# A change to a kernel

A Trainium2 kernel in raw Bass. Each change is traced through the code before it is run; then its result is given, and at the end why.

## The inputs

From the reference program:

~~~python
D_MODEL = 1024
BATCH = 1
SEQ = 512
DEPTH = 2
GDN_HEADS = 8
GDN_HEAD_DIM = 64
GDN_WIDTH = GDN_HEADS * GDN_HEAD_DIM
GDN_CONV = 4
GDN_CHUNK = 64
MLA_HEADS = 8
MLA_Q_RANK = 256
MLA_KV_RANK = 128
MLA_NOPE = 64
MLA_ROPE = 32
MLA_QK = MLA_NOPE + MLA_ROPE
MLA_V = 64
MLA_WIDTH = MLA_HEADS * MLA_V
ROPE_THETA = 10000.0
Q_BLOCK = 128
NEG_INF = -1e30
IN_SPLITS = (GDN_WIDTH, GDN_WIDTH, GDN_WIDTH, GDN_WIDTH, GDN_HEADS, GDN_HEADS, MLA_Q_RANK, MLA_KV_RANK, MLA_ROPE)
IN_COLS = sum(IN_SPLITS)
MIX_WIDTH = GDN_WIDTH + MLA_WIDTH
RWKV_HEADS = 16
RWKV_HEAD_DIM = 64
DECAY_LORA = 64
AAA_LORA = 64
GATE_LORA = 160
RWKV_GN_EPS = 64e-5
D_FF = 4 * D_MODEL
EPS = 1e-6
kernel_name = "hybrid_gdn_mla_rwkv7_adaln"
~~~

The reference program's inputs, by name, type and shape:

~~~text
x: float32 [1, 512, 1024]
c: float32 [1, 1024]
positions: int32 [1, 512]
w_mod: float32 [2, 1024, 6144]
b_mod: float32 [2, 6144]
w_in0: float32 [1, 1024, 2480]
gdn_conv_w: float32 [1, 4, 1536]
gdn_a_log: float32 [1, 8]
gdn_dt_bias: float32 [1, 8]
gdn_norm_gain: float32 [1, 64]
mla_q_norm_gain: float32 [1, 256]
mla_kv_norm_gain: float32 [1, 128]
mla_w_uq: float32 [1, 256, 768]
mla_w_ukv: float32 [1, 128, 1024]
mla_q_head_gain: float32 [1, 96]
mla_k_head_gain: float32 [1, 96]
w_out0: float32 [1, 1024, 1024]
rwkv_mu: float32 [1, 6, 1024]
rwkv_w_r: float32 [1, 1024, 1024]
rwkv_w_k: float32 [1, 1024, 1024]
rwkv_w_v: float32 [1, 1024, 1024]
rwkv_w_o: float32 [1, 1024, 1024]
rwkv_w0: float32 [1, 1024]
rwkv_w1: float32 [1, 1024, 64]
rwkv_w2: float32 [1, 64, 1024]
rwkv_a0: float32 [1, 1024]
rwkv_a1: float32 [1, 1024, 64]
rwkv_a2: float32 [1, 64, 1024]
rwkv_g1: float32 [1, 1024, 160]
rwkv_g2: float32 [1, 160, 1024]
rwkv_k_k: float32 [1, 1024]
rwkv_k_a: float32 [1, 1024]
rwkv_r_k: float32 [1, 16, 64]
rwkv_ln_gain: float32 [1, 1024]
rwkv_ln_bias: float32 [1, 1024]
w_up: float32 [2, 1024, 4096]
w_down: float32 [2, 4096, 1024]
~~~

## The kernel

This version passes the check below. Parts that the changes do not touch are left out, as marked.

~~~python
import itertools
from contextlib import ExitStack
import concourse.bass as bass
from concourse import mybir
F32 = mybir.dt.float32
I32 = mybir.dt.int32
ALU = mybir.AluOpType
ACT = mybir.ActivationFunctionType
AX = mybir.AxisListType
P = 128
S = 512
D = 1024
KT = D // P
TT = S // P
C = 64
# ... lines 16 to 21 left out
HALVES = (slice(0, C), slice(C, P))
# ... lines 23 to 31 left out
GROUPS = ((0, (0, 2)), (1, (1,)), (2, (3,)))
# ... lines 33 to 51 left out
DONE = {p: n + 1 for n, p in enumerate(ORDER)}
# ... lines 53 to 69 left out
def build(nc, I, out):
    with ExitStack() as ctx:
        def sb(name, shape, dt=F32):
            return ctx.enter_context(nc.sbuf_tensor(name, shape, dt))
        def sem(name):
            return ctx.enter_context(nc.semaphore(name))
        PS = ctx.enter_context(nc.psum_tensor("PS", [P, 8, S], F32))
        cst = sb("cst", [P, NCONST])
# ... lines 78 to 101 left out
        def side(a, c, flipped):
            return HALVES[a ^ (c & 1 if flipped else 0)]
        xT = sb("xT", [P, KT, S])
        hT = sb("hT", [P, KT, S])
        bmodT = sb("bmodT", [P, 96])
        t1T = sb("t1T", [P, T1_ROWS])
        t2T = sb("t2T", [P, T2_ROWS])
        modT = sb("modT", [P, 48])
        cond = sb("cond", [P, KT])
        cond_t = sb("cond_t", [P, 2, KT])
        sq = sb("sq", [P, 2, S])
        rs = sb("rs", [P, 2, S])
        ones1 = sb("ones1", [P, 1])
        ARENA = 40160
        arena = sb("arena", [P, ARENA])
        cursor = [0]
        def region(*shape):
# ... lines 119 to 121 left out
            a = arena[:, cursor[0]:cursor[0] + n]
# ... lines 123 to 129 left out
        xtok = region(TT, D)
# ... lines 131 to 138 left out
        mix0 = region(KT, S)
        pw = region(4, KT, P)
        EARLY_AT = cursor[0]
# ... lines 142 to 161 left out
        Grow, Brow = (arena[:, at:at + GDN_PAIRS * S].rearrange("p (a b) -> p a b", a=GDN_PAIRS)
# ... lines 163 to 178 left out
        xv = mix0
        xx = arena[:, EARLY_AT:EARLY_AT + KT * S].rearrange("p (k s) -> p k s", k=KT)
        lw1 = arena[:, FT * S:FT * S + KT * 288].rearrange("p (k f) -> p k f", k=KT)
        lwx = arena[:, FT * S + KT * 288:FT * S + KT * 544].rearrange("p (k f) -> p k f", k=KT)
        cursor[0] = KT * S
        assert cursor[0] + 7 * S <= EARLY_AT - S
        dq, dkv = mix0[:, 4:6], mix0[:, 6]
        sqk = [mix0[:, 7], arena[:, EARLY_AT - S:EARLY_AT]]
        tabq, tabk, kz = tokens(Vs[0]), tokens(Vs[1]), tokens(dgate)
        def place(at, *shape):
            keep, cursor[0] = cursor[0], at
            x = region(*shape)
            cursor[0] = keep
            return x
        PREP_AT = EARLY_AT + 10848
        ukv = place(PREP_AT, D)
        lsq = place(PREP_AT + 1024, 3, S)
        lrs = place(PREP_AT + 2560, 2, S)
# ... lines 197 to 202 stand in the diff
        BTOK1_AT, LTS_AT = EARLY_AT + S, EARLY_AT + 3072
        kT = ([place(BTOK1_AT + h * S, S) for h in range(4)] + [place(LTS_AT + h * S, S) for h in range(2)]
              + [place(PREP_AT + 7680 + h * S, S) for h in range(2)])
        prob = [place(LTS_AT + 1024 + j * 1280, 1280) for j in range(2)]
        probT = [place(LTS_AT + 3584 + j * 1280, 1280) for j in range(2)]
        assert PREP_AT + 8704 <= BROW_AT + 4 * S
        wrings = [place(17408, 2, KT, 256), None]
        last_w = [place(at, KT, 256) for at in (33376, 35424, 0, 2048)]
        late_ring = [place(PAIR_END + j * 2048, KT, 256) for j in range(2)]
        macc3 = place(KT * S, D)
        cursor[0] = 0
        hid = region(FT, S)
        MLP_AT = cursor[0]
        ring1 = [region(KT, 256) for _ in range(2)]
        macc1 = region(5 * D)
        cursor[0] = 26624
        sring = [region(2, 2, 4 * P) for _ in range(2)]
        tbuf = [region(3, 4 * 256), hT.rearrange("p k s -> p (k s)")[:, 0:3 * 1024].rearrange("p (a b) -> p a b", a=3)]
        assert cursor[0] == 33792
        sbufs = [region(4, 4 * P) for _ in range(2)]
        sfirst = place(MLP_AT - 2048, 4, 4 * P)
# ... lines 224 to 240 left out
        w_landed = [sem("w0_landed"), sem("w1_landed")]
        w_used, tile_out, tile_taken = sem("w_used"), sem("tile_out"), sem("tile_taken")
# ... lines 243 to 262 left out
        x_out, p_out, ps_ready, q_out = sem("x_out"), sem("p_out"), sem("ps_ready"), sem("q_out")
        akv_out, akv_ready, u0_out, u0_ready, wt_out = (
            sem("akv_out"), sem("akv_ready"), sem("u0_out"), sem("u0_ready"), sem("wt_out"))
        dh_out, hs_ready, w_out, us_ready, y_out = (
            sem("dh_out"), sem("hs_ready"), sem("w_out"), sem("us_ready"), sem("y_out"))
        post_sq, post_ss, post_rs, mix_ready = sem("post_sq"), sem("post_ss"), sem("post_rs"), sem("mix_ready")
        hx_ready, tap_ready = sem("hx_ready"), sem("tap_ready")
        mla_landed, lat_out, lat_taken, lat_copied, lat_sq, lat_ln, lat_rs, lat_ready = (
            sem("mla_landed"), sem("lat_out"), sem("lat_taken"), sem("lat_copied"), sem("lat_sq"), sem("lat_ln"),
            sem("lat_rs"), sem("lat_ready"))
        ang_ready, trig_ready, wkr_ready, uqx_ready, kz_ready, v_out, v_copied = (
            sem("ang_ready"), sem("trig_ready"), sem("wkr_ready"), sem("uqx_ready"), sem("kz_ready"), sem("v_out"),
            sem("v_copied"))
        hq_out, hk_out, hq_sq, hk_sq, hqs_out, kss_out, q_taken, kn_taken = (
            sem("hq_out"), sem("hk_out"), sem("hq_sq"), sem("hk_sq"), sem("hqs_out"), sem("kss_out"),
# ... lines 278 to 285 stand in the diff
        cb_zeroed = sem("cb_zeroed")
        half_done, v_whole = sem("half_done"), sem("v_whole")
        class Steps:
            def __init__(self, eng, sem_):
                self.eng, self.sem, self.n, self.off = eng, sem_, 0, 0
            def __call__(self, ins):
                self.n += 1
                ins.then_inc(self.sem, 1)
                self.eng.wait_ge(self.sem, self.off + self.n)
            def tell(self, ins, sem_, value):
                ins.then_inc(sem_, 1)
                self.eng.wait_ge(sem_, value)
            def loop(self, count, steps, body):
                start = self.n
                with self.eng.Fori(0, count) as i:
                    self.off = i * steps
                    body(i)
                assert self.n - start == steps, f"the loop has {self.n - start} steps"
                self.off, self.n = 0, start + count * steps
        small8 = sb("small8", [16, 4])
        ssq, r4 = sb("ssq", [P, TT]), sb("r4", [P, TT])
        diag = rs[:, 1].rearrange("p (t s) -> p t s", t=TT)
# ... lines 308 to 314 stand in the diff
        TIL = {"o0": 0, "o1": 8}
        DOWN_TILES = (4, 0, 5, 1, 6, 2, 7, 3)
        def pair_of(u):
            layer, v = divmod(u, UNITS)
            return layer * 20 + (v if v < UP_UNITS else UP_UNITS + (v - UP_UNITS) // 4)
        def sums_of(u):
            return sfirst if u % UNITS == 0 else sbufs[u % 2]
        def t_set(u):
            layer, v = divmod(u, UNITS)
            return layer * 17 + max(0, v - UP_UNITS + 1)
        def t_buffer(u):
            return tbuf[0 if u % UNITS < UP_UNITS else u % 2]
        def quarter(u, z, t):
            v = u % UNITS
            cols = slice(t * 256, (t + 1) * 256)
            if v < UP_UNITS:
                return hT.rearrange("p (k z) s -> p z k s", z=2)[:, z, :, cols]
# ... lines 332 to 334 left out
        def prob_at(t):
            return {0: 0, 2: P, 1: 512, 3: 768}[t]
        def turn_at(kt):
            return {0: 0, 3: 512, 1: 640, 2: 1024}[kt]
        block = ctx.enter_context(nc.Block())
        @block.sync
        def _(sp):
# ... lines 342 to 345 left out
            def start_rows(ks):
                for k in ks:
# ... lines 348 to 369 left out
            for a, name in enumerate(("mla_q_head_gain", "mla_k_head_gain")):
# ... lines 371 to 388 left out
            def stream(name, wv, rows, wring):
# ... lines 390 to 392 left out
                with sp.Fori(0, n // per) as i:
                    for s in range(per):
                        sp.wait_ge(w_used, i * per + b + s + 1)
                        r, col = s % rows, s // rows
                        sp.dma_start(wring[:, s % 2],
                                     wv[:, r * KT:(r + 1) * KT, bass.ds(i * 512 + col * 256, 256)]
                                     ).then_inc(w_landed[s % 2], 16)
# ... lines 400 to 421 left out
            stream("o0", view(I["w_out0"][0]), 1, wrings[0])
            sp.wait_ge(score_out, 24)
# ... lines 424 to 437 left out
            for c in range(4):
                if c % 2 == 0:
                    sp.wait_ge(proj_out, 4 + 4 * GDN_PAIRS + 3 * RWKV_PAIRS - 1 + c // 2)
                sp.dma_start(last_w[c], view(I["rwkv_w_o"][0])[:, :, c * 256:(c + 1) * 256]).then_inc(w_landed[c // 2], 16)
            sp.wait_ge(mix_ready, GDN_PAIRS + RWKV_PAIRS)
            parts(1)
            for t in range(TT):
                sp.wait_ge(x_ready, KT + 2 * t + 2)
                sp.dma_start(out[0, t * P:(t + 1) * P, :], xout[:, t % 2]).then_inc(out_landed[t % 2], 16)
            for b in range(2):
                sp.wait_ge(out_landed[b], 16 * TT // 2)
        @block.tensor
        def _(pe):
            def mm(o, l, r, first=True, last=True):
                return pe.matmul(o, l, r, start=first, stop=last)
# ... lines 453 to 467 left out
            def first_mods(ks):
                for k in ks:
# ... lines 470 to 474 left out
            for k in range(KT):
                if k >= 4:
                    pe.wait_ge(x_ready, k - 3)
                for t in range(TT):
                    m = pe.transpose(PS[:, X_BANKS[k % 4], t * P:(t + 1) * P], xtok[:, t, k * P:(k + 1) * P], ident)
                m.then_inc(x_T, 1)
                if k == 3:
# ... lines 482 to 484 left out
                    for t in range(TT):
# ... lines 486 to 489 left out
            for j in range(4):
                m = mm(PS[:, 7, j:16:4], rs[:, 0, j * P:(j + 1) * P], ident[:, 0:P:32])
# ... lines 492 to 497 left out
            def norm_sum(idx):
                pe.wait_ge(sq_used, idx * (KT - 1))
                mm(PS[:, 7, :], ones, rs[:, 1]).then_inc(ss_out, 1)
            def gdn_opening(products):
# ... lines 502 to 505 left out
                for k in range(KT):
                    g = k % 4
                    m = mm(PS[g * 32:(g + 1) * 32, 0, :], gatew[:, k], hT[:, k], k < 4, k >= 4)
# ... lines 509 to 517 left out
                mm(PS[0:16, 0, :], cc("fold4"), rs[:, 0]).then_inc(rows_out, 1)
# ... lines 519 to 545 left out
            def quartered(k, pw_js, banks, srcs, first, last):
                out = []
                for a, h in enumerate(HALVES):
                    for hc in HALVES:
# ... lines 550 to 590 left out
            def head_sum(b, x):
                for h in HALVES:
                    m = mm(PS[h, b, :], blk[h, h], x[h])
                return m
            def decayed(n, rw):
                pe.wait_ge(r1_ready, n)
                pe.wait_ge(fm_ready, 12 + (n - GDN_PAIRS) * 3 if rw else n * 3)
                for j, k in enumerate((S2, S3) if rw else (kf,)):
                    m = products(wide(2 * j), chunks(k), R1.rearrange("p c a t -> p c (a t)"), False, rw)
                m.then_inc(a_out, 1)
            def outputs(n, rw):
# ... lines 602 to 604 left out
                for c in range(NCH):
                    apart = rw and c % 2 == 1
                    for h in HALVES:
                        o = bank(4)[h, c // 2 + 4 * (c % 2) if rw else c]
                        mm(o, Hs[h, c], chunks(query_k[k])[h, c], True, apart)
                        if not apart:
# ... lines 611 to 613 left out
                    if apart:
                        for a, h in enumerate(HALVES):
                            s, o = HALVES[1 - a], bank(5)[h, c // 2]
# ... lines 617 to 648 left out
            def walk_steps(n, rw):
                k = n % 2
                for c in range(NCH - 1):
# ... lines 652 to 660 left out
                    if rw:
                        for a in range(2):
                            s = side(a, c, rw)
                            mm(d[HALVES[a]], ktok[k][s, c], Vs[k][s, c], True, False)
                    for a in range(2):
                        s = side(a, c, rw)
                        m = mm(d[HALVES[a]], btok[k][s, c], U[s, c], not rw, True)
# ... lines 668 to 671 left out
                    for a, h in enumerate(HALVES):
# ... lines 673 to 754 left out
            def last_products(tiles, ks):
                for half in range(2):
                    if half in [t // 4 for t in tiles]:
                        pe.wait_ge(w_landed[half], 16 * (2 + 2))
                for k in ks:
                    for t in tiles:
# ... lines 761 to 763 left out
                        if k == KT - 1:
                            pe.wait_ge(tile_taken, 4 + 8)
                        m = mm(PS[:, LAST_BANKS[t], :], last_w[t // 2][:, k, t % 2 * P:(t % 2 + 1) * P], hT[:, k],
                               k == 0, k == KT - 1)
                        if k == KT - 1:
                            m.then_inc(tile_out, 1)
# ... lines 770 to 801 left out
            def gdn_sums(i):
# ... lines 803 to 809 left out
                if i == 0:
                    for c in range(NCH):
                        for a, h in enumerate(HALVES):
                            for j, (src, n) in enumerate(((rA, 8), (rB, 16))):
# ... lines 814 to 818 left out
            def spread_gates(pairs_):
                pe.wait_ge(lw1_landed, 16)
                pe.wait_ge(rows_done, 1)
                for p in pairs_:
                    if p == GDN_PAIRS - 1:
                        pe.wait_ge(gates_ready, 1)
                    for j, (src, n) in enumerate(((rA, 8), (rB, 16))):
                        m = mm(PS[:, 2 * (p % 3) + j, :], cc("headsel")[0:n, p * P:(p + 1) * P], src[0:n])
                    m.then_inc(rows_bc, 1)
            def latents(js):
                for j in js:
# ... lines 830 to 836 left out
                    for k in range(KT):
                        w = pw[:, 3, k, 0:C] if j == 3 else pw[:, j, k]
                        o = PS[C:P, 7, :] if j == 3 else PS[:, 6 + j % 2, :]
                        m = mm(o, w, hT[:, k], k == 0, k == KT - 1)
# ... lines 841 to 858 left out
            def latent_values(tokens):
# ... lines 860 to 863 left out
                for t in tokens:
                    if t == 1:
                        pe.wait_ge(lat_copied, 5)
                    if t >= 2:
                        pe.wait_ge(v_copied, t - 1)
# ... lines 869 to 871 left out
            def queries(h):
                qb = 3 if h % 2 else 6
                if h == 0:
                    pe.wait_ge(uqx_ready, 1)
                    pe.wait_ge(v_copied, 4)
# ... lines 877 to 890 left out
            def head_sums(h):
# ... lines 892 to 894 left out
                for n, t in enumerate(TILES):
# ... lines 896 to 915 left out
                    if h < last:
                        yield from keys(h + 1)
            pairs(GDN_PAIRS, 0, False, gdn_sums, [hT] * 4, gdn_opening,
                  lambda m: (lambda: latents((0, 1)), latent_sums, lambda: heads_of(0))[m - 1](),
                  lambda m: latent_values((0, 1)) if m == 2 else iter(()), heads_of(1))
            def scores(h):
                pe.wait_ge(k_ready, h + 1)
                if h >= 2:
                    pe.wait_ge(pT_ready, 3 * (h - 1))
                for g, tiles in GROUPS:
                    for t in tiles:
                        at = SCORE_AT[t]
                        mm(PS[:, SETS[h % 2][g], at:at + (t + 1) * P],
                           qT[h][:, t * P:(t + 1) * P], kT[h][:, 0:(t + 1) * P], True, False)
# ... lines 930 to 936 stand in the diff
                        for t in range(kt, TT):
                            m = pe.transpose(PS[:, SETS[h % 2][TURN_BANK[kt]], at:at + P],
                                             prob[h % 2][:, prob_at(t) + kt * P:prob_at(t) + (kt + 1) * P], ident)
# ... lines 940 to 953 stand in the diff
            pe.wait_ge(kn_taken, 7)
            pe.wait_ge(mod_ready, 2)
            scores(0)
            pe.wait_ge(q_taken, 8)
            pe.wait_ge(kn_taken, 8)
            pe.wait_ge(k_ln, 8)
            scores(1)
            for h in range(8):
                turn_prob(h)
                if h:
# ... lines 964 to 971 stand in the diff
                        pe.wait_ge(h_ready, ready + k + 1)
# ... lines 973 to 978 stand in the diff
                    slot = c % 2
# ... lines 980 to 985 stand in the diff
                for j, (acc, ready) in enumerate(after):
                    mod_sums(acc, KT, ready, 5 - j)
                    if j == 0:
                        norm_sum(idx)
            def unit(u):
                layer, v = divmod(u, UNITS)
                up, q, c = v < UP_UNITS, pair_of(u), (v - UP_UNITS) % 4
                first, last = up or c == 0, up or c == 3
                w = sring[u % 2].rearrange("p h z (k f) -> p h z k f", k=4)
                sums, t = sums_of(u).rearrange("p n (k f) -> p n k f", k=4), t_buffer(u)
                tq = t.rearrange("p n (k s) -> p n k s", k=4)
                operands = {P1: (w[:, 0, 0], quarter(u, 0, 0)), P2: (w[:, 0, 1], quarter(u, 1, 0)),
                            P4: (w[:, 1, 1], tq[:, 1]), P6: (sums[:, 1], tq[:, 0]), P7: (sums[:, 2], tq[:, 2]),
                            P5: (sums[:, 0], quarter(u, 0, 1)), P3: (sums[:, 3], quarter(u, 1, 1))}
# ... lines 1000 to 1018 left out
            stream("o0", mix0, wrings[0], 1, ((macc2[:, 8 * 256:], 2), (macc2[:, 4 * 256:], 2)))
# ... lines 1020 to 1030 left out
            for k in range(KT):
                pe.wait_ge(h_ready, 2 * KT + k + 1)
                for j in range(2):
                    m = mm(PS[:, j, :], lwx[:, k, j * P:(j + 1) * P], hT[:, k], k == 0, k == KT - 1)
            m.then_inc(lora_out, 1)
            for j, (a, m_) in enumerate(((128, P), (256, 32))):
# ... lines 1037 to 1040 left out
            def rwkv_sums(i):
                pe.wait_ge(lw_landed, i * 64 + 64)
                for hc in HALVES:
                    for b, h in enumerate(HALVES):
                        m = mm(PS[hc, 4 + b, :], lw[h, 0, hc], lora[h, 0])
                        if hc is HALVES[1]:
# ... lines 1047 to 1069 left out
            pe.wait_ge(tile_taken, 4 + 8 + 2)
# ... lines 1071 to 1077 left out
            for t in range(TT):
# ... lines 1079 to 1086 left out
        def _(dve):
            do = Steps(dve, vec)
            tt, ts, stt = dve.tensor_tensor, dve.tensor_scalar, dve.scalar_tensor_tensor
            dve.memset(ones1[:], 1.0).then_inc(tile_taken, 4)
            dve.wait_ge(tile_taken, 4)
# ... lines 1092 to 1101 left out
            do.tell(ts(cond_t[:, 0], PS[:, 0, 96:104], 0.5, None, ALU.mult), tabs_ready, 1)
# ... lines 1103 to 1106 left out
            for layer in range(2):
                for g in SCALE:
                    at = layer * 48 + g
                    do(ts(bmodT[:, at:at + KT], bmodT[:, at:at + KT], 1.0, None, ALU.add))
            def mod_columns(w, o, used, value):
                do(ts(o, w[:, 0], cond[:, 0:1], None, ALU.mult))
# ... lines 1113 to 1116 left out
            for t in range(TT):
                ins = ts(diag[:, t], ident, r4[:, t:t + 1], None, ALU.mult)
                if t < TT - 1:
                    do(ins)
                else:
                    do.tell(ins, diag_ready, 1)
            dve.wait_ge(rstd_ready, 1)
            for k in range(KT):
                dve.wait_ge(x_ready, k + 1)
                do.tell(tt(hT[:, k], xT[:, k], PS[:, 6, :], ALU.mult), hx_ready, k + 1)
# ... lines 1127 to 1133 left out
            def rope_turns():
                do(ts(angle, PS[C:P, 4, :], freq, None, ALU.mult))
                do(ts(turn, angle, 1.0 / TWO_PI, phase, ALU.mult, ALU.add))
                do(ts(turn, turn, MAGIC, None, ALU.add))
                do(ts(turn, turn, -MAGIC, None, ALU.add))
            def rope_angles():
                for const in (C1, C2, C3):
                    do(stt(angle, turn, -const, angle, ALU.mult, ALU.add))
                do(ts(angle, angle, shift, None, ALU.add))
                do(ts(angle, angle, 3.1415925, None, ALU.min))
                do.tell(ts(angle, angle, -3.1415925, None, ALU.max), ang_ready, 1)
# ... lines 1145 to 1148 left out
            def norm(idx):
                half = idx % 2
                dve.wait_ge(rstd_ready, idx + 1)
                for k in range(KT):
                    do.tell(stt(hT[:, k], xT[:, k], modT[:, SCALE[half] + k:SCALE[half] + k + 1],
                                rs[:, 0], ALU.mult, ALU.mult), hx_ready, idx * KT + k + 1)
# ... lines 1155 to 1159 left out
            def rest_steps(b, done=None):
                w, o = mwring2[b % 2], macc2[:, b * 256:(b + 1) * 256]
                dve.wait_ge(rest_landed[b % 2], 16 * (b // 2 + 1))
                do(ts(o, w[:, 0], cond[:, 0:1], None, ALU.mult))
# ... lines 1164 to 1170 left out
            def late_steps():
                for n in range(20, 24):
                    w, o = late_ring[n % 2], macc3[:, (n - 20) * 256:(n - 19) * 256]
                    dve.wait_ge(late_landed[n % 2], 16 * (n // 2 + 1))
                    do(ts(o, w[:, 0], cond[:, 0:1], None, ALU.mult))
# ... lines 1176 to 1188 left out
            do.tell(dve.tensor_copy(rs[:, 0], PS[:, 3, :]), mwsum_ready, 2)
            mod_finish(0, 0, 0, 16)
            for k in range(KT):
                do.tell(ts(hT[:, k], hT[:, k], modT[:, SCALE[0] + k:SCALE[0] + k + 1],
# ... lines 1193 to 1197 left out
            do(ts(hgains[QK:QK + HALF], hgains[QK:QK + HALF], -1.0, None, ALU.mult))
            rC = tmp[0:16]
            dve.wait_ge(rows_out, 1)
            do.tell(dve.tensor_copy(rs[:, 0], PS[:, 0, :]), rows_t, 2)
# ... lines 1202 to 1204 left out
            do(ts(t1T[:, T1["w0"]:T1["w0"] + 16], t1T[:, T1["w0"]:T1["w0"] + 16], 0.5, None, ALU.mult))
            do(ts(t2T[:, 0:48], t2T[:, 0:48], 0.5, None, ALU.mult))
            dve.wait_ge(rows_out, 2)
            do(ts(rA, PS[0:16, 0, :], small8[:, 0:1], None, ALU.add))
# ... lines 1209 to 1212 left out
            do(ts(rA, rA, 0.0, None, ALU.max))
            do(tt(rA, rA, rE, ALU.add))
            do(ts(rC, rA, small8[:, 2:3], -1.0, ALU.mult, ALU.mult))
            do(dve.tensor_tensor_scan(rA, reset[0:16, :], rC, 0.0, ALU.mult, ALU.add))
            do(ts(rB, rB, 0.5, 0.5, ALU.mult, ALU.add))
# ... lines 1218 to 1304 left out
            def gdn_prepare(i):
                n = i + 1
                z = zf[n % 3]
                for j, x in enumerate((qf, kf, vf)):
# ... lines 1309 to 1319 left out
                for j, (x, t) in enumerate(((qf, S1), (kf, S2), (vf, S3))):
# ... lines 1321 to 1338 left out
                do(ts(S1, S1, 0.0, None, ALU.min))
# ... lines 1340 to 1343 left out
                do.tell(tt(kf, kf, rs[:, 1], ALU.mult), fm_ready, i * 3 + 1)
                yield
                do(stt(qf, qf, float(C) ** -0.5, rs[:, 0], ALU.mult, ALU.mult))
# ... lines 1347 to 1361 left out
            def gdn_settle(i):
                yield
                yield
                if i == GDN_PAIRS - 1:
                    for h in range(4):
                        scaled(h)
                    row_scales(0)
                dve.wait_ge(post_rs, i + 1)
                do(tt(mix0[:, i], PS[:, 4, :], rs[:, 0], ALU.mult))
                do.tell(stt(mix0[:, i], mix0[:, i], t2T[:, 51:52], zf[(i + 1) % 3], ALU.mult, ALU.mult), mix_ready, i + 1)
            def latent_norms():
                dve.wait_ge(trig_ready, 1)
                do(ts(tabk[C:P], tabq[C:P], hgains[C:P, 1:2], None, ALU.mult))
                do(ts(tabq, tabq, hgains[:, 0:1], None, ALU.mult))
                yield
                dve.wait_ge(lat_copied, 4)
                do.tell(tt(kz[C:P], PS[C:P, 7, :], tabk[C:P], ALU.mult), kz_ready, 1)
                yield
                dve.wait_ge(lat_rs, 2)
# ... lines 1381 to 1386 stand in the diff
                do.tell(tt(qT[h], PS[:, 3 if h % 2 else 6, :], tabq, ALU.mult), q_taken, h + 1)
            def rotated_heads():
                for h in range(4):
                    yield from rest_steps(h, 1 if h == EARLY_BLOCKS - 1 else None)
                    rotated(h)
                    yield
            def scaled(h):
                dve.wait_ge(k_rs, h + 1)
                dve.wait_ge(pool_, 2 + h + 1)
                do.tell(tt(kT[h], kT[h], rk[:, h % 4], ALU.mult), k_ready, h + 1)
            def row_scales(g):
                dve.wait_ge(rq_exp, g + 1)
                do(ts(rqs[:, g * 16:(g + 1) * 16], rqt[:, g * 16:(g + 1) * 16], float(QK) ** -0.5, None, ALU.mult))
            nothing = lambda: iter(())
            pairs(GDN_PAIRS, 0, False, gdn_prepare, lambda i: None, gdn_settle,
                  lambda m: {2: latent_norms, 3: rotated_heads}.get(m, nothing)())
            rotated(4)
# ... lines 1404 to 1412 stand in the diff
                    b = SETS[h % 2][g]
                    for k, t in enumerate(tiles):
                        do(dve.tensor_reduce(mx[:, col + k:col + k + 1],
                                             PS[:, b, SCORE_AT[t]:SCORE_AT[t] + (t + 1) * P], AX.X, ALU.max))
# ... lines 1417 to 1448 stand in the diff
                        sq_used, (idx - 1) * (KT - 1) + k)
            def out_projection(name, idx, block, blocks):
                do(dve.tensor_copy(gate_cols[:], modT[:, GATE[0]:GATE[0] + KT]))
                at = 0
                for j in range(KT):
                    dve.wait_ge(tile_out, TIL[name] + j + 1)
                    do.tell(stt(xT[:, j], PS[:, LAST_BANKS[j] if idx == 3 else j % 4, :], gate_cols[:, j:j + 1], xT[:, j], ALU.mult, ALU.add),
                            tile_taken, TIL[name] + j + 5)
                    if j >= 2:
                        square_sum(idx, j - 1)
                    while at < len(blocks) and at * 6 < len(blocks) * (j + 1):
                        block(*blocks[at])
                        at += 1
                square_sum(idx, KT - 1)
# ... lines 1463 to 1488 left out
            def combine(u):
# ... lines 1490 to 1496 left out
                def to_x(tile_, t, value, last):
                    x = xT[:, tile_, t * 256:(t + 1) * 256]
                    ins = stt(x, value, gate_cols[:, tile_:tile_ + 1], x, ALU.mult, ALU.add)
                    if last:
                        do.tell(ins, x_done, layer * KT + DOWN_TILES.index(tile_) + 1)
                    else:
                        do(ins)
# ... lines 1504 to 1555 left out
            hooks = {v: [lambda n=n: late_block(n)] for n, v in enumerate(MOD_UNITS)}
# ... lines 1557 to 1559 left out
            for v, ks in ((25, (2, 3)), (29, (4, 5))):
                hooks[v] = [lambda k=k: square_sum(2, k) for k in ks]
# ... lines 1562 to 1564 left out
            for n, (a, j) in enumerate(((0, 1), (C, 4))):
# ... lines 1566 to 1571 left out
            def mixed(x, j, k, value):
                col = t1T[:, j * KT + k:j * KT + k + 1]
                do.tell(stt(x[:, k], xx[:, k], col, hT[:, k], ALU.mult, ALU.add), xmix_ready, value)
            def gate_part(j, r):
                dve.wait_ge(proj_vec, 12 + j - 1)
                do.tell(ts(lora[0:r, j], lora[0:r, j], 0.5, 0.5, ALU.mult, ALU.add), lora_ready, j + 6)
            dve.wait_ge(h_ready, 3 * KT)
            do(ts(xx[:, :, 0:1], hT[:, :, 0:1], -1.0, None, ALU.mult))
            for k in range(KT):
                do(tt(xx[:, k, 1:S], hT[:, k, 0:S - 1], hT[:, k, 1:S], ALU.subtract))
# ... lines 1582 to 1596 left out
            def rwkv_prepare(i):
# ... lines 1598 to 1600 left out
                do(ts(S1, S1, -0.5 * DECAY, -0.5 * DECAY, ALU.mult, ALU.add))
                do(ts(S2, S2, 0.5, 0.5, ALU.mult, ALU.add))
                yield
                do(ts(th, S2, -1.0, kac, ALU.add, ALU.mult))
# ... lines 1605 to 1617 left out
                do(tt(tmp, tmp, rs[:, 0], ALU.mult))
# ... lines 1619 to 1632 left out
                do.tell(ts(spare[:, 0:1], egC[n % 3][:, 0:1], 1.0, None, ALU.mult), r1_ready, n)
            def rwkv_centre(i):
                do.tell(tt(sq[:, 1], post, post, ALU.mult), post_sq, 4 + i * 2 + 2)
            def rwkv_settle(i):
                n = i + GDN_PAIRS + 1
                dve.wait_ge(post_rs, n)
                do(tt(post, post, rs[:, 1], ALU.mult))
                yield
                do(ts(post, post, t1T[:, T1["ln_g"] + i:T1["ln_g"] + i + 1], t1T[:, T1["ln_b"] + i:T1["ln_b"] + i + 1],
# ... lines 1642 to 1645 left out
                do.tell(tt(hT[:, i], post, zf[n % 3], ALU.mult), mix_ready, n)
# ... lines 1647 to 1656 left out
        def _(act):
# ... lines 1658 to 1663 left out
            for t in range(TT):
                do(fn(sq.rearrange("p a s -> p (a s)"), xtok[:, t], ACT.Square, accum_out=ssq[:, t:t + 1]))
            def rsqrt(o, ps, scale, eps, sem_, value):
                do(fn(o, ps, ACT.Ln, scale=scale, bias=eps))
                do.tell(fn(o, o, ACT.Exp, scale=-0.5), sem_, value)
            def squares(idx, first, last):
                for k in range(first, last):
# ... lines 1671 to 1673 left out
                    else:
                        act.wait_ge(tile_taken, 4 + (8 if idx == 3 else 0) + k + 1)
# ... lines 1676 to 1678 left out
            def norm(idx, done=0):
                if idx:
# ... lines 1681 to 1684 left out
                    rsqrt(rs[:, 0], PS[:, 7, :], 1.0 / D, eps6, rstd_ready, idx + 1)
                else:
                    rsqrt(r4[:], ssq[:], 1.0 / D, eps6, r4_ready, 1)
                    for k in range(KT):
                        act.wait_ge(x_T, k + 1)
                        do.tell(fn(xT[:, k], PS[:, X_BANKS[k % 4], :], ACT.Copy), x_ready, k + 1)
                    return
                for k in range(KT):
                    act.wait_ge(hx_ready, idx * KT + k + 1)
                    at = SHIFT[idx % 2] + k
                    do.tell(fn(hT[:, k], hT[:, k], ACT.Identity, bias=modT[:, at:at + 1]), h_ready, idx * KT + k + 1)
            norm(0)
            def gdn_opening():
# ... lines 1698 to 1701 left out
                do.tell(fn(rE, rE, ACT.Ln, bias=one[0:16]), rows_l, 1)
                do.tell(fn(rB, PS[0:16, 0, :], ACT.Tanh, scale=0.5), rows_l, 2)
# ... lines 1704 to 1708 left out
            def inverse_turns(n):
                for lv in range(2, LEVELS):
                    act.wait_ge(q_out, 5 * (n - 1) + lv - 1)
                    do.tell(fn(two(XTs), duo(3), ACT.Copy), xt_ready, 6 * (n - 1) + lv)
                    yield
            def first_half(m, base, rw, count, copies, prepare, settle, afterwards):
# ... lines 1715 to 1732 left out
                if 0 <= m + 1 < count and rw:
                    act.wait_ge(akv_out, n + 1 - GDN_PAIRS)
                    do.tell(fn(two(AKV), duo(1), ACT.Copy), akv_ready, n + 1)
            def second_half(m, base, rw, count, copies, square):
# ... lines 1737 to 1745 left out
                if levelled:
                    act.wait_ge(wt_out, n + 1)
                    do.tell(fn(two(WTs), two(bank(5)) if rw else duo(0), ACT.Copy), wts_ready, n + 1)
                if coming:
                    act.wait_ge(r1_ready, r)
                    do.tell(fn(chunks(query_k[k]), R1[:, :, 1] if rw else chunks(RT), ACT.Copy), query_ready, r)
                if levelled:
                    act.wait_ge(u0_out, n + 1)
                    do.tell(fn(two(U), duo(0 if rw else 2), ACT.Copy), u0_ready, n + 1)
                if coming:
                    if rw:
                        act.wait_ge(vs_out, r)
                        do.tell(fn(two(Vs[k]), duo(2), ACT.Copy), vs_ready, r - GDN_PAIRS)
                        act.wait_ge(ktok_out, r - GDN_PAIRS)
                        do.tell(fn(two(ktok[k]), duo(0), ACT.Copy), ktok_ready, r - GDN_PAIRS)
                    act.wait_ge(atok_out, r)
                    do.tell(fn(two(atok), two(bank(5)) if rw else duo(2), ACT.Copy), atok_ready, r)
                    act.wait_ge(btok_out, r)
                    do.tell(fn(two(btok[k]), duo(2) if rw else two(bank(0)), ACT.Copy), btok_ready, r)
                    act.wait_ge(at_out, 2 * r)
                    do.tell(fn(two(XTs), duo(0 if rw else 2), ACT.Copy), xt_ready, 6 * (r - 1) + 1)
# ... lines 1767 to 1781 left out
            def gdn_copy(pair_, j):
                act.wait_ge(proj_out, pair_ * 4 + (j | 1 if pair_ else j) + 5)
                do.tell(fn(cb[:, j, 3:3 + S], PS[:, 6 + j % 2, :], ACT.Copy), proj_act, pair_ * 5 + j + 1)
            def gdn_tap(pair_, j):
                at = j * 4 + pair_
                do.tell(fn((qf, kf, vf)[j], cb[:, j, 0:S], ACT.Copy, scale=t2T[:, at:at + 1]), tap_ready, pair_ * 3 + j + 1)
            def copy_gates(pairs_):
                for p in pairs_:
                    act.wait_ge(rows_bc, p + 1)
                    do(fn(Grow[:, p], PS[:, 2 * (p % 3), :], ACT.Copy))
                    ins = fn(Brow[:, p], PS[:, 2 * (p % 3) + 1, :], ACT.Copy)
                    if p in (0, GDN_PAIRS - 1):
                        do.tell(ins, gates_ready, 1 if p == 0 else 2)
                    else:
                        do(ins)
            def copy_z(i):
                act.wait_ge(proj_out, i * 4 + 8)
                do.tell(fn(zf[(i + 1) % 3], PS[:, 7, :], ACT.Copy, scale=0.5), proj_act, i * 5 + 4)
            def gdn_prepare(i, turns):
# ... lines 1801 to 1809 left out
                for j, (x, t) in enumerate(((qf, S1), (kf, S2), (vf, S3))):
# ... lines 1811 to 1815 left out
                for j, x in enumerate((qf, kf)):
# ... lines 1817 to 1822 left out
                for j in range(2):
                    do(fn(rs[:, j], PS[:, 4 + j, :], ACT.Ln, bias=eps12))
                for j in range(2):
                    do.tell(fn(rs[:, j], rs[:, j], ACT.Exp, scale=-0.5), head_rs, i * 2 + j + 1)
# ... lines 1827 to 1833 left out
            def gdn_settle(i):
                act.wait_ge(post_ss, i + 1)
                rsqrt(rs[:, 0], PS[:, 5, :], 1.0 / C, eps6, post_rs, i + 1)
            act.wait_ge(cb_zeroed, 1)
            def copy_latent(j):
                act.wait_ge(lat_out, j + 1)
                do.tell(fn((dq[:, 0], dq[:, 1], dkv)[j], PS[:, 6 + j % 2, :], ACT.Copy), lat_copied, j + 1)
            def norm_latents():
                copy_latent(2)
                act.wait_ge(lat_out, 4)
                do(fn(sqk[0][C:QK], PS[C:QK, 7, :], ACT.Square))
                do.tell(fn(sqk[1][C:QK], PS[C:QK, 7, :], ACT.Square), lat_copied, 4)
                for j, x in enumerate((dq[:, 0], dq[:, 1], dkv)):
                    do.tell(fn(lsq[:, j], x, ACT.Square), lat_sq, j + 1)
                act.preload_act_table_set(LN_TABLE)
                act.wait_ge(lat_out, 5)
                do.tell(fn(lrs[:, 0], PS[:, 6, :], ACT.Ln, scale=1.0 / 256, bias=eps6), lat_ln, 1)
                act.wait_ge(lat_out, 6)
                do.tell(fn(lrs[:, 1], PS[:, 7, :], ACT.Ln, scale=1.0 / 128, bias=eps6), lat_ln, 2)
                for j in range(2):
                    do.tell(fn(lrs[:, j], lrs[:, j], ACT.Exp, scale=-0.5), lat_rs, j + 1)
                act.wait_ge(lat_out, 7)
                do.tell(fn(krot[C:P], PS[C:P, 6, :], ACT.Copy), lat_copied, 5)
            def copy_values(tokens):
                for t in tokens:
                    act.wait_ge(v_out, t + 1)
                    do.tell(fn(vall[:, t].rearrange("p h d -> p (h d)"), PS[:, 7 - t % 2, :], ACT.Copy), v_copied, t + 1)
            def key_scale(h):
                act.wait_ge(kss_out, h + 1)
                if h >= 4:
                    act.wait_ge(k_ready, h - 3)
                do.tell(fn(rk[:, h % 4], PS[:, KSS_BANK[h], :], ACT.Ln, scale=1.0 / QK, bias=eps6), k_ln, h + 1)
            def square_head(h):
                act.wait_ge(hq_out, h + 1)
                if h >= 2:
                    act.wait_ge(hqs_out, h - 1)
                    act.wait_ge(kss_out, h - 1)
                do.tell(fn(sqq[h % 2][0:QK], PS[0:QK, 3 if h % 2 else 6, :], ACT.Square), hq_sq, h + 1)
                act.wait_ge(hk_out, h + 1)
                kn = PS[0:C, 4 if h > 4 and h % 2 else 7, :]
                do.tell(fn(sqk[h % 2][0:C], kn, ACT.Square), hk_sq, h + 1)
                do.tell(fn(kT[h][0:C], kn, ACT.Copy, scale=hgains[0:C, 1:2]), kn_taken, h + 1)
            def square_heads(g):
                for h in range(g * 4, g * 4 + 4):
# ... lines 1878 to 1881 left out
                part = slice(g * 16, (g + 1) * 16)
                do.tell(fn(rqt[:, part], PS[:, 2, part], ACT.Ln, scale=1.0 / QK, bias=eps6), rq_ln, g + 1)
                do.tell(fn(rqt[:, part], rqt[:, part], ACT.Exp, scale=-0.5), rq_exp, g + 1)
                for h in range(g * 4, g * 4 + 4):
                    do.tell(fn(rk[:, h % 4], rk[:, h % 4], ACT.Exp, scale=-0.5), k_rs, h + 1)
            def gdn_afterwards(m):
                if m == 1:
                    copy_latent(0)
                    copy_latent(1)
                if m == 2:
                    norm_latents()
                if m == 3:
                    copy_values((2, 3))
                    square_heads(0)
# ... lines 1896 to 1910 stand in the diff
                        do(ins)
            def copy_turned(h):
                if h >= 2:
                    act.wait_ge(o_out, h - 1)
                for n, (b, at, w) in enumerate(((2, 0, 512), (0, 512, 512), (1, 1024, 256))):
                    act.wait_ge(pT_out, 3 * h + n + 1)
                    do.tell(fn(probT[h % 2][:, at:at + w], PS[:, SETS[h % 2][b], 0:w], ACT.Copy), pT_ready, 3 * h + n + 1)
            for h in range(8):
                exponentials(h, 0)
                if h:
                    copy_turned(h - 1)
                exponentials(h, 1)
                exponentials(h, 2)
            copy_turned(7)
            def first_product(u):
# ... lines 1926 to 1929 left out
                do.tell(fn(p1s, PS[:, P1, 0:256], ACT.Copy), p1_taken, q + 1)
            def mlp(layer):
                for v in range(UNITS):
                    u = layer * UNITS + v
                    if v >= UP_UNITS:
# ... lines 1935 to 1941 left out
                        continue
                    first_product(u)
                    n = 64 * layer + 4 * v
                    for j, (x, step, tile_, t) in enumerate(((c11, 1, v, 0), (c21, 4, v + 16, 0), (c22, 6, v + 16, 1),
# ... lines 1946 to 1953 left out
            do.tell(fn(lora[:, 1], PS[:, 1, :], ACT.Copy), lora_ready, 5)
            act.wait_ge(lora_ready, 6)
            do.tell(fn(lora[0:C, 0], lora[0:C, 0], ACT.Tanh), lora_ready, 7)
            for j, m_ in ((2, P), (3, 32)):
                act.wait_ge(lora_out, j)
                do.tell(fn(lora[0:m_, j], PS[0:m_, j, :], ACT.Tanh, scale=0.5), proj_vec, 12 + j - 1)
            def rwkv_copy(pair_, j):
# ... lines 1961 to 1965 left out
                if j == 1:
                    kkc = t1T[:, T1["k_k"] + pair_:T1["k_k"] + pair_ + 1]
                    do(fn(tmp, PS[:, 7, :], ACT.Copy, scale=kkc))
                    do.tell(fn(sq[:, 0], PS[:, 7, :], ACT.Square, scale=kkc), head_sq, 8 + pair_ * 2 + 1)
                do.tell(fn((qf, kf, vf)[j], PS[:, 6 + j % 2, :], ACT.Copy), proj_act, 20 + pair_ * 6 + j + 1)
            def rwkv_prepare(i, turns):
# ... lines 1972 to 1975 left out
                do.tell(fn(S1, PS[:, 4, :], ACT.Tanh, scale=0.5, bias=w0c), proj_act, 20 + i * 6 + 4)
                act.wait_ge(low_out, i * 3 + 5)
                do.tell(fn(S2, PS[:, 5, :], ACT.Tanh, scale=0.5, bias=a0c), proj_act, 20 + i * 6 + 5)
# ... lines 1979 to 1982 left out
                do.tell(fn(zf[n % 3], PS[:, 5, :], ACT.Copy), proj_act, 20 + i * 6 + 6)
# ... lines 1984 to 1986 left out
                rsqrt(rs[:, 0], PS[:, 5, :], 1.0, eps12, head_rs, 8 + i + 1)
                next(turns, None)
                act.wait_ge(d_in, 12 + i + 1)
                do(fn(RT, S3, ACT.Exp, scale=-1.0))
# ... lines 1991 to 1993 left out
            def rwkv_settle(i):
                act.wait_ge(post_ss, 4 + i + 1)
                rsqrt(rs[:, 1], PS[:, 5, :], 1.0 / C, epsgn, post_rs, i + GDN_PAIRS + 1)
# ... lines 1997 to 2000 left out
            for q in range(2 * TT):
# ... lines 2002 to 2005 left out
                do.tell(fn(xout[:, t % 2, hf * S:(hf + 1) * S], PS[:, q % 2, :], ACT.Copy), x_ready, KT + q + 1)
        @block.gpsimd
        def _(pool):
# ... lines 2009 to 2037 left out
            pool.wait_ge(tile_taken, 4 + 8)
            for n, (layer, b) in enumerate(LATE_BLOCKS):
# ... lines 2040 to 2051 left out
        at, n = CONST_COLS[name]
# ... lines 2053 to 2094 left out
~~~

## The check

Each version is built for the chip and then run in the instruction-level simulator with its race detector on. The run must end, and the outputs must be finite and agree with the reference within bounds. A version can fail by a data race, a semaphore race, a deadlock, NaN or inf, wrong values, a read of memory that it has not written, or a refusal by the build. The simulator fills memory that was never written with NaN and refuses most reads of bytes that still belong to an earlier tile.

## Change 1, to the kernel above

~~~diff
--- before.py
+++ after.py
@@ -197,6 +197,11 @@
         rk = place(PREP_AT + 1024, 4, S)
         krot = place(PREP_AT + 3584, S)
         vall = place(PREP_AT + 4096, TT, 8, C)
+        ONES_AT, VALL_AT = PREP_AT + 3072, PREP_AT + 4096
+        ones64 = place(ONES_AT, C)
+        def ones_and_values(kt, h):
+            apart = VALL_AT + (kt * 8 + h) * C - ONES_AT
+            return arena[:, ONES_AT:ONES_AT + 2 * apart].rearrange("p (b x) -> p b x", b=2)[:, :, 0:C]
         sqq = [place(PREP_AT + 6144 + j * S, S) for j in range(2)]
         qT = [place(KT * S + h * S, S) for h in range(7)] + [place(PREP_AT + 7168, S)]
         uqx = place(PAIR_END, 2, 8, P)
@@ -278,8 +283,8 @@
             sem("q_taken"), sem("kn_taken"))
         k_ln, k_rs, k_ready, rq_ln, rq_exp = (
             sem("k_ln"), sem("k_rs"), sem("k_ready"), sem("rq_ln"), sem("rq_exp"))
-        score_out, max_ready, exp_ready, prob_ready = (
-            sem("score_out"), sem("max_ready"), sem("exp_ready"), sem("prob_ready"))
+        score_out, max_ready, exp_ready = (
+            sem("score_out"), sem("max_ready"), sem("exp_ready"))
         pT_out, pT_ready, o_out, o_ready = sem("pT_out"), sem("pT_ready"), sem("o_out"), sem("o_ready")
         xmix_ready, lora_out, lora_ready = sem("xmix_ready"), sem("lora_out"), sem("lora_ready")
         out_landed = [sem("out0_landed"), sem("out1_landed")]
@@ -308,7 +313,7 @@
         hgains = sb("hgains", [P, 2])
         rqs = sb("rqs", [P, 32])
         rqt = sb("rqt", [P, 32])
-        soft = sb("soft", [P, 2, 4, 4])
+        soft = sb("soft", [P, 2, 2, 4])
         gate_cols = sb("gate_cols", [P, KT])
         one = cc("eps")[:, 3:4]
         BLK = {"o0": 0, "o1": 4}
@@ -930,7 +935,7 @@
                         m = mm(PS[:, SETS[h % 2][g], at + t * P:at + (t + 1) * P], ident, causal, False, True)
                     m.then_inc(score_out, 1)
             def turn_prob(h):
-                pe.wait_ge(prob_ready, h + 1)
+                pe.wait_ge(exp_ready, 3 * h + 3)
                 for kts in ((0,), (1, 3), (2,)):
                     for kt in kts:
                         at = TURN_AT[kt]
@@ -940,14 +945,13 @@
                             at += P
                     m.then_inc(pT_out, 1)
             def values(h):
-                a, p = h % 2, h // 2
                 pe.wait_ge(pT_ready, 3 * h + 3)
-                if a == 0 and p >= 2:
-                    pe.wait_ge(o_ready, p - 1)
+                if h >= 2:
+                    pe.wait_ge(o_ready, h - 1)
                 if h == 0:
                     pe.wait_ge(rq_ln, 2)
                 for kt in range(TT):
-                    m = mm(PS[a * C:(a + 1) * C, 5 if p % 2 else 2, kt * P:S], vall[:, kt, h],
+                    m = mm(PS[:, 5 if h % 2 else 2, kt * P:S], ones_and_values(kt, h),
                            probT[h % 2][:, turn_at(kt):turn_at(kt) + S - kt * P], kt == 0, kt == TT - 1)
                 m.then_inc(o_out, 1)
             pe.wait_ge(q_taken, 7)
@@ -964,8 +968,6 @@
                     values(h - 1)
                 if h < 6:
                     scores(h + 2)
-            values(7)
-            pe.wait_ge(o_ready, 4)
             def tile(j, src, first, last, base, slot, mt, ready, wring):
                 for k in range(KT):
                     if ready is not None:
@@ -973,6 +975,17 @@
                     m = mm(PS[:, j, :], wring[:, slot, k, mt * P:(mt + 1) * P], src[:, base + k],
                            first and k == 0, last and k == KT - 1)
                 return m
+            def begun_tile(t, ks):
+                for k in ks:
+                    if k >= 4:
+                        pe.wait_ge(o_ready, 2 * (k - 4) + 2)
+                    m = mm(PS[:, t, :], wrings[0][:, 0, k, t * P:(t + 1) * P], mix0[:, k], k == 0, k == KT - 1)
+                return m
+            pe.wait_ge(w_landed[0], 16)
+            pe.wait_ge(tile_taken, 2)
+            begun_tile(0, range(KT - 1))
+            values(7)
+            begun_tile(1, range(KT - 1))
             def stream(name, src, wring, idx, after):
                 b, t0 = BLK[name], TIL[name]
                 for c in range(4):
@@ -980,6 +993,9 @@
                     pe.wait_ge(w_landed[slot], ((b + c) // 2 + 1) * 16)
                     for mt in range(2):
                         t = 2 * c + mt
+                        if c == 0:
+                            begun_tile(t, range(KT - 1, KT)).then_inc(tile_out, 1)
+                            continue
                         pe.wait_ge(tile_taken, t0 + t + 1)
                         tile(t % 4, src, True, True, 0, slot, mt, None, wring).then_inc(tile_out, 1)
                     mm(PS[0:1, 7, 0:1], ones1[:], ones1[:]).then_inc(w_used, 1)
@@ -1381,6 +1397,7 @@
                 for x, g, r in ((dq[:, 0], 48, 0), (dq[:, 1], 49, 0)):
                     do(stt(x, x, t2T[:, g:g + 1], lrs[:, r], ALU.mult, ALU.mult))
                 do.tell(stt(dkv, dkv, t2T[:, 50:51], lrs[:, 1], ALU.mult, ALU.mult), lat_ready, 1)
+                do(dve.memset(ones64, 1.0))
                 yield
             def rotated(h):
                 dve.wait_ge(hq_sq, h + 1)
@@ -1404,9 +1421,9 @@
             mod_finish(0, 1, 16, 16 + 2 * EARLY_BLOCKS, at=0)
             for h in range(5, 8):
                 rotated(h)
-            def softmax(h):
-                mx, negm, den, rden = (soft[:, h % 2, j] for j in range(4))
-                pr, col = prob[h % 2], 0
+            def maxima(h):
+                mx, negm = (soft[:, h % 2, j] for j in range(2))
+                col = 0
                 for g, tiles in GROUPS:
                     dve.wait_ge(score_out, 3 * h + g + 1)
                     n = len(tiles)
@@ -1417,32 +1434,24 @@
                     do.tell(stt(negm[:, col:col + n], mx[:, col:col + n], -1.0, rqs[:, h * 4 + col:h * 4 + col + n],
                                 ALU.mult, ALU.mult), max_ready, 3 * h + g + 1)
                     col += n
-                col = 0
-                for g, tiles in GROUPS:
-                    dve.wait_ge(exp_ready, 3 * h + g + 1)
-                    n = len(tiles)
-                    do(dve.reciprocal(rden[:, col:col + n], den[:, col:col + n]))
-                    for k, t in enumerate(tiles):
-                        x = pr[:, prob_at(t):prob_at(t) + (t + 1) * P]
-                        ins = ts(x, x, rden[:, col + k:col + k + 1], None, ALU.mult)
-                        if t == TT - 1:
-                            do.tell(ins, prob_ready, h + 1)
-                        else:
-                            do(ins)
-                    col += n
-            def take_values(p):
-                dve.wait_ge(o_out, 2 * p + 2)
-                do.tell(dve.tensor_copy(mix0[:, 4 + p], PS[:, 5 if p % 2 else 2, :]), o_ready, p + 1)
-            softmax(0)
-            for h in range(1, 8):
-                softmax(h)
-                if h < 5:
-                    scaled(h + 3)
-                if h == 2:
+            def take_values(h):
+                a, b, r = h % 2, 5 if h % 2 else 2, rs[C:P, h % 2]
+                dve.wait_ge(o_out, h + 1)
+                do(dve.reciprocal(r, PS[0:C, b, :]))
+                do.tell(tt(mix0[HALVES[a], 4 + h // 2], PS[C:P, b, :], r, ALU.mult), o_ready, h + 1)
+            maxima(0)
+            maxima(1)
+            scaled(4)
+            for h in range(8):
+                if h:
+                    take_values(h - 1)
+                if h < 6:
+                    maxima(h + 2)
+                if h == 0:
                     row_scales(1)
-                if h >= 3 and h % 2:
-                    take_values((h - 3) // 2)
-            take_values(3)
+                if h < 3:
+                    scaled(h + 5)
+            take_values(7)
             def square_sum(idx, k):
                 dve.wait_ge(sq_ready, (idx - 1) * KT + k + 1)
                 do.tell(tt(rs[:, 1], sq[:, 0] if k == 1 else rs[:, 1], sq[:, k % 2], ALU.add),
@@ -1896,15 +1905,14 @@
             pairs(GDN_PAIRS, 0, False, gdn_copy, gdn_prepare, gdn_square, gdn_settle, gdn_afterwards)
             square_heads(1)
             def exponentials(h, g):
-                negm, den = soft[:, h % 2, 1], soft[:, h % 2, 2]
+                negm = soft[:, h % 2, 1]
                 tiles = GROUPS[g][1]
                 act.wait_ge(max_ready, 3 * h + g + 1)
                 for t in tiles:
                     col = TILES.index(t)
                     ins = fn(prob[h % 2][:, prob_at(t):prob_at(t) + (t + 1) * P],
                              PS[:, SETS[h % 2][g], SCORE_AT[t]:SCORE_AT[t] + (t + 1) * P], ACT.Exp,
-                             bias=negm[:, col:col + 1], scale=rqs[:, h * 4 + col:h * 4 + col + 1],
-                             accum_out=den[:, col:col + 1])
+                             bias=negm[:, col:col + 1], scale=rqs[:, h * 4 + col:h * 4 + col + 1])
                     if t == tiles[-1]:
                         do.tell(ins, exp_ready, 3 * h + g + 1)
                     else:
~~~

### Trace

1. Hunks in order.
 - Layout: `ones64` at PREP_AT+3072 (64 columns), and the view `ones_and_values(kt, h)`.
 - Semaphores: `prob_ready` goes.
 - `soft` shrinks to [P,2,2,4].
 - `turn_prob` waits `exp_ready` 3h+3.
 - `values`: output is all 128 partitions, bank 2 for even h and 5 for odd h, with `o_ready` h-1.
 - `values(7)` moves, and the wait for `o_ready` 4 goes.
 - `begun_tile` writes banks 0 and 1 from `wrings[0]` slot 0 and `mix0`. `stream` finishes those tiles at c == 0.
 - DVE: a memset of `ones64`; `softmax` becomes `maxima`; `take_values` runs per head and divides, using `rs[C:P, h % 2]`; the loop is reordered.
 - ACT: no `accum_out`.

2. Space of `ones64`. Relative to PREP_AT, `rk` is 1024..3072, `lrs` 2560..3584, `krot` 3584..4096 and `vall` 4096..6144. So `ones64` (3072..3136) lies in `lrs[:, 1]` and touches neither `rk` nor `krot`. Is `lrs[:, 1]` still needed? Its last printed reader is the `dkv` product, issued with `do.tell(..., lat_ready, 1)`, which makes DVE wait for its completion before the memset. ACT's write of it was awaited with `lat_rs` 2. Safe.

3. The view. For kt=0, h=0: apart = 1024, so the second block starts at PREP_AT+4096, which is `vall[:, 0, 0]`. For kt=1, h=3: apart = 1024+11*64 = 1728, giving 4800, and `vall[:, 1, 3]` is 4096+704 = 4800. For kt=3, h=7: apart = 1024+1984 = 3008, and the slice spans 6016 columns. 17408 (`wrings[0]`) fits the end of `probT`, EARLY_AT+3072+3584+2560, for EARLY_AT = 8192. PREP_AT would then be 19040 and the slice ends at 28128, inside 40160. The stationary operand has dims [128][2][64], 128 columns in all, steps within 16 bits. The partition comes from dim 0 only, as the Trainium skill's SBUF page demands. The Trainium skill does not say whether the builder takes this three-dim fp32 weight; its general operand description has several free dims.

4. Does PE see the ones? The memset is a completed DVE step before `maxima(0)`. `max_ready` leads to ACT's `exp_ready`, then `turn_prob`, then `pT_ready`, and `values(0)` waits for that. Ordered.

5. Numbers. Columns 0..63 of the weight are ones, so PSUM partitions 0..63 hold the sum over keys and 64..127 hold the unnormalised values. kt=0 covers 0:512 with start; kt=1..3 accumulate on kt*128:512. One group owns the whole bank, so the skill's zero-region clearing cannot hit another half. Masked entries are exp of about -1e30, hence 0. The divisor is positive everywhere. Dividing after the product equals the old scaling before it.

6. `take_values(h)`. `reciprocal` reads PS[0:64] and writes `rs` on 64..127; the multiply reads PS[64:128] and `rs[64:128]` and writes `mix0` at half h%2. Each instruction has one PSUM tensor input, satisfying the PSUM page's limit, and only the multiply has an SBUF input. Starts are 0 or 64. `do` orders the read of r after its write. Is `rs` in use elsewhere? ACT's next printed write is the later norm, behind sums that need all tiles; the `square_sum` writes to `rs[:, 1]` come later on DVE. GDN uses ended before `rotated(4)`. No printed overlap.

7. `mix0[:, 4:7]` held dq and dkv, and `mix0[:, 7]` held `sqk[0]`. Head 0 is now stored after `o_out` 1 instead of 2. All query, key and head-sum matmuls precede `values(0)` on PE, and matmuls complete in order, so those reads are over.

8. Output banks. `values(0)` waits `rq_ln` 2 for bank 2. `values(1)` now enters bank 5 one head earlier; earlier ACT readers are covered by exponentials following them in order, and DVE readers by `max_ready`. `values(2)` needs `o_ready` 1, the end of `take_values(0)`; `values(5)` needs 4, head 3 in bank 5; `values(7)` needs 6, head 5. Each bank is free on reuse.

9. `turn_prob(h)`. Within a group, tiles before the last finish through `do`, so `exp_ready` 3h+3 covers all of prob. The maxima reads precede the exponentials. ACT rewrites `prob[0]` for head 2 only after scores(2), which PE issues after `turn_prob(0)`; completion order holds for matmuls.

10. Is `negm[h % 2]` overwritten early by `maxima(h+2)`? It waits for scores(h+2), which wait `pT_ready` 3(h+1). Copies of head h come after its exponentials. No.

11. Deadlock walk.
 - DVE does maxima 0 and 1, then scaled(4), then maxima(2).
 - PE does turn(0), then scores(2), needing `pT_ready` 3. ACT's copy_turned(0) comes after exponentials(1,0), which needs `max_ready` 4, already given.
 - h=1: PE does turn(1), values(0), scores(3); DVE does take(0), maxima(3), scaled(6). copy_turned(1) needs exponentials(2,0), `max_ready` 7, from maxima(2).
 - h=2: scores(4) needs `k_ready` 5 (scaled(4), done) and `pT_ready` 9, behind exponentials(3,0).
 - h=5: values(4) needs `o_ready` 3, then scores(7); DVE does take(4), maxima(7).
 - h=6 and 7: takes 5 and 6, then take(7). copy_turned(7) needs `o_out` 6.
 - `row_scales(1)` runs before maxima(4). `k_ready` counts 5..8 stay monotone. No cycle.

12. `begun_tile`. For k=4,5,6 the waits are `o_ready` 2, 4, 6, that is, both heads of each pair. Before `values(7)` this asks only for head 5's take, whose `o_out` 6 was given at PE's h=6. k=7 runs after `values(7)` and waits 8. Flags: k==0 starts, k==7 stops. Bank 0 holds an open group while `values(7)` uses bank 5. The dummy matmul into bank 7 comes after `o_ready` 8.

13. Are banks 0 and 1 free? The `tile_taken` 2 wait is already met by the initial 4, so it protects nothing. Bank 1 follows `values(7)`, which waited `pT_ready` 24. Bank 0 follows only `pT_ready` 21 from `values(6)`, which frees the even set. `SETS` is left out. scores(0) starts before `q_taken` 8 and `kn_taken` 8, whose banks are 3 and 4, so those suit the odd set, leaving one more odd bank among 0, 1, 6, 7. Only bank 0 there would fail; nothing printed shows it.

14. Weights. Slot 0 must land before `values(7)`. SP's "o0" stream stands before its wait for `score_out` 24; its preceding waits and the first `w_used` increments are left out. Slot 1 overlaps `rk`, whose last reader scaled(7) now runs at DVE h=2, before the new wait. Slot 0 is unchanged by the diff. At c=0 the `w_landed` wait is again 16. c=1 uses banks 2 and 3 after `o_ready` 8 and `pT_ready` 24: free.

15. Does the c==0 branch break another stream? The only printed PE call is "o0"; the last projection uses `last_products`. Hidden waits on `o_ready`, whose total rises from 4 to 8, cannot be seen.

16. Weighing: no printed line shows a fault. The riskiest new access is the early `begun_tile(0)` into bank 0. On printed lines it is closed by `values(6)` having passed `pe.wait_ge(pT_ready, 3 * h + 3)`, provided bank 0 is in the even set. Next come the three-dim weight and the unseen SP waits. The forecast is that the version passes.

Verdict before the run: it passes the check (chance of passing: 77 in 100).

### Result

The version was refused by the build.

~~~text
AssertionError: matmul: the stationary operand (lhsT) lowers to [[40160, 128], [1024, 2], [1, 64]], which must be a [K, M] pattern with exactly one free dimension (got 3 dims including the partition dim); slice or rearrange lhsT so its free dims merge (the compiler back end: "RHS AP can only have one free dimension")
  line 454, in build: @block.tensor
  line 968, in _: values(h - 1)
  line 954, in values: m = mm(PS[:, 5 if h % 2 else 2, kt * P:S], ones_and_values(kt, h),
  line 457, in mm: return pe.matmul(o, l, r, start=first, stop=last)
~~~

## Trying a fix

The message refuses the stationary operand of the product in `values`: [40160, 128] is the arena's row step over the partitions, [1024, 2] the step from the ones to `vall[:, 0, 0]`, and [1, 64] the columns. That is two free dims where one is allowed. The change's `ones_and_values` makes them: `apart` is VALL_AT - ONES_AT = 1024 for kt 0, head 0, and grows with each later slice of `vall`, so it never equals C and the dims never merge. Steps 3 and 16 left this point open. A repair has to give each matmul weights whose free dims merge into one. Two products do so, `ones64` into partitions 0 to 63 and `vall[:, kt, h]` into 64 to 127, with no copy of the values and no new space. `begun_tile` takes contiguous weights and needs no change.

~~~diff
--- before.py
+++ after.py
@@ -198,9 +198,5 @@
         krot = place(PREP_AT + 3584, S)
         vall = place(PREP_AT + 4096, TT, 8, C)
-        ONES_AT, VALL_AT = PREP_AT + 3072, PREP_AT + 4096
-        ones64 = place(ONES_AT, C)
-        def ones_and_values(kt, h):
-            apart = VALL_AT + (kt * 8 + h) * C - ONES_AT
-            return arena[:, ONES_AT:ONES_AT + 2 * apart].rearrange("p (b x) -> p b x", b=2)[:, :, 0:C]
+        ones64 = place(PREP_AT + 3072, C)
         sqq = [place(PREP_AT + 6144 + j * S, S) for j in range(2)]
         qT = [place(KT * S + h * S, S) for h in range(7)] + [place(PREP_AT + 7168, S)]
@@ -952,6 +948,7 @@
                     pe.wait_ge(rq_ln, 2)
                 for kt in range(TT):
-                    m = mm(PS[:, 5 if h % 2 else 2, kt * P:S], ones_and_values(kt, h),
-                           probT[h % 2][:, turn_at(kt):turn_at(kt) + S - kt * P], kt == 0, kt == TT - 1)
+                    for half, w in zip(HALVES, (ones64, vall[:, kt, h])):
+                        m = mm(PS[half, 5 if h % 2 else 2, kt * P:S], w,
+                               probT[h % 2][:, turn_at(kt):turn_at(kt) + S - kt * P], kt == 0, kt == TT - 1)
                 m.then_inc(o_out, 1)
             pe.wait_ge(q_taken, 7)
~~~

Each weight now has one free dim of 64 columns. The two accumulation groups share a bank but lie in different quadrants, so neither `start` clears the other's bits, and `o_out` still rises once per head, on the last product. The sums and values land where `take_values` reads them. The build stopped before the vector and scalar code, so a second fault may follow: the bank of `begun_tile(0)`, left-out waits on `o_ready`, or the reuse of `rs`. A pass is likelier than not. Chance of passing: 74 in 100.

The patched version passed the check.

The run confirms that both products build, that the two groups in one bank keep their own sums, and that the code hidden behind the refusal passes; the patched version was not run on a chip. The patch cures the fault. It keeps the late division and the early tiles, and gives up the single product that yields sums and values together: each key tile now takes two. Nothing printed shows another place to mend.

## Why change 1 failed

With an inner step of 1, as here, two free dims of more than one element each merge only if the outer step equals the inner extent, and outside `DoubleRow` a stationary operand must be [K, M] with exactly one free dim. The builder applies this rule, and its message quotes the compiler back end for it. Before the change the weight was `vall[:, kt, h]` alone, one contiguous run of `C` columns, so the rule was met for every head and key tile.

On a chip. The build refuses this version, so no program exists and nothing reaches a chip.

The trace in hindsight. Step 3 left the deciding point open, and the forecast in step 16 was wrong. Step 3 formed the exact operand, "[128][2][64]", and set against the doubt only that "its general operand description has several free dims". Room for several dims in a general engine operand does not show that the weight operand may have them. The printed kernel gave a warning: the weights whose layouts and slices are both printed, such as `lwx[:, k, j * P:(j + 1) * P]`, `pw[:, j, k]` and `vall[:, kt, h]`, end in a single run, and among them this helper was the first to keep two separated blocks. Step 16 listed the weight second, behind bank 0, though each of the 32 products depended on it.

The same step fitted 17408 to an `EARLY_AT` of 8192. The printed assert gives 8192 as a lower bound, since 4096 + 3584 must be at most `EARLY_AT - S`; the value itself is not printed. Its bounds claim and step 14's overlap of slot 1 with `rk` rest on that guess. The bank 0 doubt concerns code that the patch leaves alone, and the patched version passed with it.

To carry over. When a change builds a matmul's stationary operand from two separate blocks, write out its step and count pairs and check that the free dims merge into one; here a block distance other than the block width of 64 means that the build refuses it.
